# A change to a kernel

A Trainium2 kernel in Tile. Each change is traced through the code before it is run; then its result is given, and at the end why.

## The inputs

From the reference program:

~~~python
D_MODEL = 1024
BATCH = 1
SEQ = 1024
DEPTH = 2
CHUNK = 64
EPS = 1e-6
D_CONV = D_MODEL // 2
N_CONV_GROUPS = 4
CONV_WIDTH = 31
D_POOL = D_MODEL // 2
POOL_WINDOWS = (2, 4, 8, 16)
N_POOL_GROUPS = len(POOL_WINDOWS)
POOL_GROUP = D_POOL // N_POOL_GROUPS
HG_HEADS = 8
HG_DK = D_MODEL // HG_HEADS
HG_DV = HG_DK
D_HG = HG_HEADS * HG_DK
D_FF = -(-8 * D_MODEL // (3 * 256)) * 256
N_EVEN = (DEPTH + 1) // 2
N_ODD = DEPTH // 2
kernel_name = "hybrid_conformer_pool_hgrn2_trunk"
_drawn_inputs = setup_inputs
def setup_inputs(seed: int = 0) -> dict:
    key = jax.random.key(seed)
    ks = jax.random.split(key, 20)
    nrm = lambda k, shape, s: jax.random.normal(k, shape, jnp.float32) * s
    gain = lambda k, shape: 1.0 + 0.05 * jax.random.normal(k, shape, jnp.float32)
    d_in0 = 2 * D_CONV + D_POOL
    return {
        "x": jax.random.normal(ks[0], (BATCH, SEQ, D_MODEL), jnp.float32),
        "norm_mix_g": gain(ks[1], (DEPTH, D_MODEL)),
        "norm_ffn_g": gain(ks[2], (DEPTH, D_MODEL)),
        "final_g": gain(ks[3], (D_MODEL,)),
        "cp_w_in": nrm(ks[4], (N_EVEN, D_MODEL, d_in0), D_MODEL ** -0.5),
        "cp_dw_w": nrm(ks[5], (N_EVEN, CONV_WIDTH, D_CONV), CONV_WIDTH ** -0.5),
        "cp_dw_b": nrm(ks[6], (N_EVEN, D_CONV), 0.01),
        "cp_ln_g": gain(ks[7], (N_EVEN, D_CONV)),
        "cp_ln_b": nrm(ks[8], (N_EVEN, D_CONV), 0.01),
        "cp_pool_w": nrm(ks[9], (N_EVEN, N_POOL_GROUPS, POOL_GROUP, POOL_GROUP), POOL_GROUP ** -0.5),
        "cp_pool_scale": gain(ks[10], (N_EVEN, D_POOL)),
        "cp_w_out": nrm(ks[11], (N_EVEN, D_CONV + D_POOL, D_MODEL), (D_CONV + D_POOL) ** -0.5),
        "hg_w_in": nrm(ks[12], (N_ODD, D_MODEL, 4 * D_HG), D_MODEL ** -0.5),
        "hg_lb_logits": nrm(ks[13], (DEPTH, D_HG), 0.1),
        "hg_gn_g": gain(ks[14], (N_ODD, D_HG)),
        "hg_w_out": nrm(ks[15], (N_ODD, D_HG, D_MODEL), D_HG ** -0.5),
        "ffn_w1": nrm(ks[16], (DEPTH, D_MODEL, D_FF), D_MODEL ** -0.5),
        "ffn_w3": nrm(ks[17], (DEPTH, D_MODEL, D_FF), D_MODEL ** -0.5),
        "ffn_w2": nrm(ks[18], (DEPTH, D_FF, D_MODEL), D_FF ** -0.5),
    }
def setup_inputs(seed=0):
    import zlib
    import numpy as np
    out = dict(_drawn_inputs(seed))
    spreads = {}
    factors = {'cp_dw_b': 4.37, 'cp_ln_b': 8.0, 'hg_gn_g': 2.713}
    for name, (base, spread) in spreads.items():
        noise = np.random.default_rng([zlib.crc32(name.encode()), seed]).standard_normal(out[name].shape)
        drawn = base * np.exp(spread * noise) if base else spread * noise
        out[name] = __import__('jax').numpy.asarray(drawn.astype(out[name].dtype))
    for name, factor in factors.items():
        out[name] = (out[name] * factor).astype(out[name].dtype)
    return out
~~~

## The kernel

This version passes the check below. Parts that the changes do not touch are left out, as marked.

~~~python
from contextlib import ExitStack, nullcontext
import numpy as np
import concourse.bass as bass
import concourse.tile as tile
from concourse import mybir
from concourse._compat import with_exitstack
F32 = mybir.dt.float32
F32R = mybir.dt.float32r
I32 = mybir.dt.int32
U8 = mybir.dt.uint8
AF = mybir.ActivationFunctionType
ALU = mybir.AluOpType
AX = mybir.AxisListType
P = 128
T = 1024
D = 1024
KT = D // P
H = 512
NH = T // H
DCONV = 512
CW = 31
NC4 = DCONV // P
PAD = 32
HEADS = 8
EPS = 1e-6
PH = 4
PG = P // PH
PT = T // PH
PS = (CW - 2 + PH) // PH + 1
RSQRT_MAGIC = float(0x5F3759DF)
R_MIX, R_FFN, R_DWB, R_LNG, R_LNB, R_PSC, R_GN, R_LB, R_FIN, R_END = 0, 16, 32, 36, 40, 44, 48, 56, 72, 80
@with_exitstack
def trunk(ctx: ExitStack, tc: tile.TileContext, a, out):
    nc = tc.nc
    PSUM = bass.MemoryType.PSUM
    const = ctx.enter_context(tc.tile_pool(name="const", bufs=1))
    dram = ctx.enter_context(tc.tile_pool(name="dram", bufs=1, space=bass.MemoryType.DRAM))
    actp = ctx.enter_context(tc.tile_pool(name="actp", bufs=1))
    psg = ctx.enter_context(tc.tile_pool(name="psg", bufs=4, space=PSUM))
    psm = ctx.enter_context(tc.tile_pool(name="psm", bufs=4, space=PSUM))
    nacc = ctx.enter_context(tc.tile_pool(name="nacc", bufs=3))
    wpool = ctx.enter_context(tc.tile_pool(name="wpool", bufs=1))
    NACT, NRAW, NSPLIT = 72, 2, 3
    HI = 1_000_000
    def gbank(name):
        return psg.tile([P, H], F32, tag="g", name=name)
    def mbank(name):
        return psm.tile([P, H], F32, tag="m", name=name)
    def act(name):
        return actp.tile([P, H], F32R, tag="act", name=name, bufs=NACT)
    def f32(t):
        return t.bitcast(F32)
    ident = const.tile([P, P], F32, name="ident")
    prow = actp.tile([P, H], F32, tag="act", name="prow", bufs=NACT)[:R_END, :P]
    dwrow = actp.tile([P, H], F32, tag="act", name="dwrow", bufs=NACT)[:CW * NC4, :P]
    masks = const.tile([P, 9, 64], U8, name="masks")
# ... lines 57 to 60 left out
    ones_r = const.tile([P, P], F32R, name="ones")
    ones = f32(ones_r)
    nc.scalar.activation(ones_r, ident, AF.Identity, scale=0.0, bias=1.0)
    prm = const.tile([P, R_END], F32, name="prm")
    lb = const.tile([P, HEADS], F32, name="lb")
    oml = const.tile([P, HEADS], F32, name="oml")
    def setup_params():
        pt = mbank("pt_prm")
        nc.tensor.transpose(pt[:, :R_END], prow, ident[:R_END, :R_END])
        nc.vector.tensor_copy(prm, pt[:, :R_END])
    def setup_taps(dww):
        pw = mbank("pt_dww")
        nc.tensor.transpose(pw[:, :CW * NC4], dwrow, ident[:CW * NC4, :CW * NC4])
        nc.vector.tensor_copy(dww.rearrange("p j c -> p (j c)"), pw[:, :CW * NC4])
    def setup_lower_bounds():
        l0, l1 = prm[:, R_LB:R_LB + 8], prm[:, R_LB + 8:R_LB + 16]
        e = const.tile([P, 2, HEADS], F32, name="lb_e")
        m = const.tile([P, HEADS], F32, name="lb_m")
# ... lines 79 to 89 left out
    small = ctx.enter_context(tc.tile_pool(name="small", bufs=4))
    def rsqrt(v, n, name):
        y = small.tile([P, 8], F32, tag="rs_y", name=f"y_{name}")[:, :n]
        t = small.tile([P, 8], F32, tag="rs_t", name=f"t_{name}")[:, :n]
        nc.vector.tensor_scalar(y.bitcast(I32), v.bitcast(I32), -0.5, RSQRT_MAGIC, ALU.mult, ALU.add)
        for _ in range(3):
            nc.vector.scalar_tensor_tensor(t, y, -0.5, y, ALU.mult, ALU.mult)
            nc.vector.tensor_tensor(t, t, v, ALU.mult)
            nc.vector.scalar_tensor_tensor(y, t, 1.5, y, ALU.add, ALU.mult)
        return y
    def mean_rsqrt(ss, n, count, name):
        v = small.tile([P, 8], F32, tag="rs_v", name=f"v_{name}")[:, :n]
        nc.vector.tensor_scalar(v, ss, 1.0 / count, EPS, ALU.mult, ALU.add)
        return rsqrt(v, n, name)
    uid = [0]
    def load(src, shape, leng=None):
        uid[0] += 1
        i, n = uid[0], shape[0] * shape[1]
        raw = wpool.tile([P, 1024], F32, tag="wraw", name=f"wr{i}", bufs=NRAW)[:, :n]
        wh = wpool.tile([P, 1024], F32R, tag="wh", name=f"wh{i}", bufs=NSPLIT)[:, :n]
        wl = wpool.tile([P, 1024], F32R, tag="wl", name=f"wl{i}", bufs=NSPLIT)[:, :n]
        nc.sync.dma_start(out=raw.rearrange("p (a b) -> p a b", a=shape[0]), in_=src)
        nc.scalar.copy(wh, raw)
        (leng or nc.vector).tensor_tensor(wl, raw, f32(wh), ALU.subtract)
        v = lambda t: t.rearrange("p (a b) -> p a b", a=shape[0])
        return v(wh), v(wl)
    def cols(w, m0, nm=1, k0=0, nk=None):
        nk = nk or w.shape[0] // P
        return w[k0 * P:(k0 + nk) * P, m0 * P:(m0 + nm) * P].rearrange("(a p) b -> p a b", p=P), (nk, nm * P)
    last_product = []
    def gemm_steps(ps, w, mo, xs):
        wh, wl = w
        for k, (xh, xl) in enumerate(xs):
            lh, ll = wh[:, k, mo * P:(mo + 1) * P], wl[:, k, mo * P:(mo + 1) * P]
            with tc.issue_after(last_product[0]) if k == 0 and last_product else nullcontext():
                nc.tensor.matmul(ps, lh, xh, start=k == 0, stop=False)
            nc.tensor.matmul(ps, lh, xl, start=False, stop=False)
            mm = nc.tensor.matmul(ps, ll, xh, start=False, stop=k == len(xs) - 1)
            yield
        last_product[:] = [mm.ins]
    def gemm(*args):
        for _ in gemm_steps(*args):
            pass
    def split(src, name, scale=None):
        hi, lo = act(f"{name}h"), act(f"{name}l")
        if scale is None:
            nc.scalar.copy(hi, src)
            nc.vector.tensor_tensor(lo, src, f32(hi), ALU.subtract)
        else:
            nc.scalar.activation(hi, src, AF.Copy, scale=scale)
            nc.vector.scalar_tensor_tensor(lo, src, scale, f32(hi), ALU.mult, ALU.subtract)
        return hi, lo
    hd = [dram.tile([P, T], F32, name=f"hd{k}") for k in range(KT)]
    def staged(name):
        return actp.tile([P, H], F32, tag="act", name=name, bufs=NACT)
    def temp(name):
        return nacc.tile([P, H], F32, tag="tmp", name=name)
    def broadcast(y, name, bank=mbank):
        yh = small.tile([P, 4], F32R, tag="bc_h", name=f"yh_{name}")
        yl = small.tile([P, 4], F32, tag="bc_l", name=f"yl_{name}")
        nc.vector.tensor_copy(yh, y)
        nc.vector.tensor_tensor(yl, y, f32(yh), ALU.subtract)
        bc = bank(f"bc_{name}")
        for i, v in enumerate((f32(yh), yl)):
            dg = temp(f"dg{i}_{name}").bitcast(F32R)
            nc.vector.tensor_tensor(dg.rearrange("p (t q) -> p t q", q=P), ident.unsqueeze(1).to_broadcast([P, 4, P]),
                                    v.unsqueeze(2).to_broadcast([P, 4, P]), ALU.mult)
            nc.tensor.matmul(bc, ones_r, dg, start=i == 0, stop=i == 1)
        return bc
    class Norm:
        def __init__(self, name, grow, last=False):
            self.name, self.grow, self.last = name, grow, last
            self.acc = [None] * NH
            self.xs = [[None] * KT for _ in range(NH)]
        def squares(self, k, hf, h, t0=0, n=H):
            t = slice(t0, t0 + n)
            if k == 0:
                if t0 == 0:
                    self.acc[hf] = nacc.tile([P, H], F32, tag="nacc", name=f"nacc_{self.name}{hf}", bufs=2)
                nc.scalar.activation(self.acc[hf][:, t], h[:, t], AF.Square)
            else:
                sq = temp(f"sq_{self.name}{k}_{hf}_{t0}")[:, :n]
                nc.scalar.activation(sq, h[:, t], AF.Square)
                acc = self.acc[hf][:, t]
                (nc.vector if self.last else nc.gpsimd).tensor_tensor(acc, acc, sq, ALU.add)
        def gain(self, k):
            return prm[:, self.grow + k:self.grow + k + 1]
        def gather(self, k, hf, h, t0=0, n=H):
            self.squares(k, hf, h, t0, n)
            if self.last:
                self.xs[hf][k] = h
                nc.scalar.activation(h[:, t0:t0 + n], h[:, t0:t0 + n], AF.Copy, scale=self.gain(k))
            else:
                self.xs[hf][k] = split(h, f"hn_{self.name}{k}_{hf}", scale=self.gain(k))
        def rstd(self, hf, t0=0, n=H):
            nt = n // P
            ps = mbank(f"ss_{self.name}{hf}_{t0}")
            for t in range(nt):
                o = t0 + t * P
                nc.tensor.matmul(ps[:, t:t + 1], self.acc[hf][:, o:o + P], ones[:, 0:1], start=True, stop=True)
            return mean_rsqrt(ps[:, :nt], nt, D, f"{self.name}{hf}_{t0}")
        def rows(self, hf, y):
            ps = broadcast(y, f"{self.name}{hf}")
            bc = nacc.tile([P, H], F32, tag="nacc", name=f"bcs_{self.name}{hf}", bufs=2)
            nc.scalar.copy(bc, ps)
            return bc
    class PairNorm(Norm):
        def __init__(self, name, grow):
            super().__init__(name, grow)
            self.h = [[None] * KT for _ in range(NH)]
            self.ops = {z: [None] * (KT // 2) for z in ("b11", "b21", "b22", "t1", "t2", "t3", "t4")}
        def gather(self, k, hf, h, t0=0, n=H):
# ... lines 202 to 210 left out
            (h11, h21), (h12, h22) = (x[k - 1:k + 1] for x in self.h)
            t1 = temp(f"{nm}t1r_{i}")
            nc.vector.tensor_tensor(t1, h12, h11, ALU.subtract)
            nc.scalar.activation(t1, t1, AF.Copy, scale=ge)
            ops["t1"][i] = split(t1, f"{nm}t1_{i}")
            t2 = temp(f"{nm}t2r_{i}")
            nc.vector.scalar_tensor_tensor(t2, h22, go, t1, ALU.mult, ALU.subtract)
            ops["t2"][i] = split(t2, f"{nm}t2_{i}")
            t4 = temp(f"{nm}t4r_{i}")
            nc.vector.scalar_tensor_tensor(t4, h21, go, t2, ALU.mult, ALU.subtract)
            ops["t4"][i] = split(t4, f"{nm}t4_{i}")
            t3 = temp(f"{nm}t3r_{i}")
            nc.scalar.activation(t3, h12, AF.Copy, scale=ge)
            nc.vector.scalar_tensor_tensor(t3, h22, go, t3, ALU.mult, ALU.subtract)
            ops["t3"][i] = split(t3, f"{nm}t3_{i}")
            ops["b22"][i] = split(h22, f"{nm}b22_{i}", scale=go)
    def half(hf):
        return slice(hf * H, (hf + 1) * H)
    def accumulate(k, hf, ps, name):
        o = temp(f"ev_{name}{k}_{hf}")
        nc.scalar.copy(o, ps)
        nc.gpsimd.dma_start(out=hd[k][:, half(hf)], in_=o, accum_op=ALU.add)
    def fetch(k, hf, name):
        h = staged(f"h_{name}{k}_{hf}")
        nc.sync.dma_start(out=h, in_=hd[k][:, half(hf)])
        return h
    class Ahead:
        def __init__(self, name, order):
            self.name, self.order, self.got = name, list(order), {}
        def __call__(self, k, hf):
            i = self.order.index((k, hf))
            for kk in self.order[:i + 3]:
                if kk not in self.got:
                    self.got[kk] = fetch(*kk, self.name)
            return self.got[k, hf]
    def add_residual(h, ps, t0=0, n=H):
        nc.vector.tensor_tensor(h[:, t0:t0 + n], h[:, t0:t0 + n], ps, ALU.add)
    def put_back(k, hf, h):
        nc.scalar.dma_start(out=hd[k][:, half(hf)], in_=h)
    def layer0_mixer(norm_next):
        with tc.tile_pool(name="m0", bufs=2, reuse_waits="tile") as pool:
            xs = [[None] * KT for _ in range(NH)]
            rs, ys = [None] * NH, [None] * NH
            def load_x(hf):
                xt = []
                for t in range(4):
                    xt.append([staged(f"x{hf}_{t}_{i}") for i in range(2)])
                    for i in range(2):
                        nc.sync.dma_start(out=xt[t][i], in_=a["x"][0, hf * H + t * P:hf * H + (t + 1) * P, i * H:(i + 1) * H])
                return xt
            def squares(hf, xt):
                v = small.tile([P, 8], F32, tag="x_ss", name=f"x_ss{hf}", bufs=2)
                for t in range(4):
                    for i in range(2):
                        nc.scalar.activation(temp(f"xq{hf}_{t}_{i}"), xt[t][i], AF.Square,
                                             accum_out=v[:, 4 * i + t:4 * i + t + 1])
                return v
            def row_norms(hf, v):
                nc.vector.tensor_tensor(v[:, :4], v[:, :4], v[:, 4:], ALU.add)
                ys[hf] = mean_rsqrt(v[:, :4], 4, D, f"x{hf}")
                ps = broadcast(ys[hf], f"x{hf}")
                rs[hf] = nacc.tile([P, H], F32, tag="nacc", name=f"bcs_x{hf}", bufs=2)
                nc.scalar.copy(rs[hf], ps)
            def transpose_in(hf, xt, k, bank=mbank):
                ps = bank(f"xT{hf}_{k}")
                for t in range(4):
                    o = k % 4 * P
                    nc.tensor.transpose(ps[:, t * P:(t + 1) * P], xt[t][k // 4][:, o:o + P], ident)
                return ps
            def keep(hf, k, ps):
                xs[hf][k] = split(ps, f"hn0_{k}_{hf}", scale=prm[:, R_MIX + k:R_MIX + k + 1])
            def hold(hf, k, ps):
                h = temp(f"h0_{k}_{hf}")
                if k % 2:
                    nc.vector.tensor_copy(h, ps)
                else:
                    nc.scalar.copy(h, ps)
                put_back(k, hf, h)
            ats = [None] * NC4
            def glu_tile(c):
                if c < NC4 - 1:
                    at = pool.tile([P, PAD + T], F32, tag="a", name=f"a{c}", bufs=2)
                    nc.gpsimd.memset(at[:, :PAD], 0.0)
                else:
                    at = [staged(f"a{c}_{i}") for i in range(2)]
                ats[c] = at
                return at
            def glu(at, c, wv, wg, halves=range(NH)):
                pvs = []
                for hf in halves:
                    pv = gbank(f"av{c}_{hf}")
                    gemm(pv, wv, 0, xs[hf])
                    pvs.append(pv)
                for hf, pv in zip(halves, pvs):
                    pg = gbank(f"ag{c}_{hf}")
                    gemm(pg, wg, 0, xs[hf])
                    sg = temp(f"sg{c}_{hf}")
                    nc.vector.tensor_tensor(sg, pg, rs[hf], ALU.mult)
                    nc.scalar.activation(sg, sg, AF.Sigmoid)
                    if c < NC4 - 1:
                        o = at[:, PAD + hf * H:PAD + (hf + 1) * H]
                        nc.vector.tensor_tensor(o, pv, rs[hf], ALU.mult)
                        nc.vector.tensor_tensor(o, o, sg, ALU.mult)
                        continue
                    v = temp(f"av{c}_{hf}s")
                    nc.vector.tensor_tensor(v, pv, rs[hf], ALU.mult)
                    v, sg = (x.rearrange("p (t r) -> p t r", r=PH) for x in (v, sg))
                    for i in range(2):
                        o = at[i].rearrange("p (r t) -> p t r", r=2)[:, hf * PT // 2:(hf + 1) * PT // 2, :]
                        nc.vector.tensor_tensor(o, v[:, :, 2 * i:2 * i + 2], sg[:, :, 2 * i:2 * i + 2], ALU.mult)
            w_in = a["cp_w_in"][0]
            w_out = a["cp_w_out"][0]
            with tc.high_priority(offset=2 * HI):
                x0 = load_x(0)
                setup_params()
                dww = pool.tile([P, CW, NC4], F32, name="dww", bufs=1)
                setup_taps(dww)
                wv = load(*cols(w_in, 0), leng=nc.gpsimd)
                at = glu_tile(0)
                v0 = squares(0, x0)
                pend = [(0, k, transpose_in(0, x0, k, gbank if 3 < k < 7 else mbank)) for k in range(KT)]
                for p in pend:
                    keep(*p)
                wg = load(*cols(w_in, 4), leng=nc.gpsimd)
                x1 = load_x(1)
                for p in pend:
                    hold(*p)
                for k in range(KT):
                    ps = transpose_in(1, x1, k)
                    keep(1, k, ps)
                    hold(1, k, ps)
                row_norms(0, v0)
                glu(at, 0, wv, wg, [0])
                row_norms(1, squares(1, x1))
                glu(at, 0, wv, wg, [1])
            for i in range(0, 9, 5):
                m = min(5, 9 - i)
                mrow = staged(f"mrow{i}")[:, :m * 64]
                nc.sync.dma_start(out=mrow, in_=a["c_masks"][:, i * 64:(i + m) * 64])
                nc.gpsimd.tensor_copy(masks[:, i:i + m], mrow.rearrange("p (l t) -> p l t", t=64))
            band = pool.tile([P, 2, NC4, P], F32, name="band", bufs=1)
            nc.sync.dma_start(out=band, in_=a["c_band"].rearrange("p (b g t) -> p b g t", b=2, t=P))
            bprev = pool.tile([P, NC4, 16], F32, name="bprev", bufs=1)
            nc.sync.dma_start(out=bprev, in_=a["c_bprev"].rearrange("p (g t) -> p g t", t=16))
            ybuf = [[staged(f"y{c}_{hf}") for hf in range(NH)] for c in range(NC4)]
            def tap(at, j, t0, n):
                o = PAD - CW + 1 + j + t0
                return at[:, o:o + n]
            def conv(c, hf):
                acc, at, t0, n = ybuf[c][hf], ats[c], hf * H, H
                for j in range(CW):
                    if j == 0:
                        nc.vector.tensor_scalar(acc, tap(at, j, t0, n), dww[:, j, c:c + 1],
                                                prm[:, R_DWB + c:R_DWB + c + 1], ALU.mult, ALU.add)
                    else:
                        nc.vector.scalar_tensor_tensor(acc, tap(at, j, t0, n), dww[:, j, c:c + 1], acc,
                                                       ALU.mult, ALU.add)
            traw = pool.tile([P, PH * PS * PH], F32, name="traw", bufs=1)
            nc.sync.dma_start(out=traw, in_=a["conv_taps"])
            taps = [pool.tile([P, PH * PS * PH], F32, name=f"taps{z}", bufs=1) for z in "hl"]
            nc.scalar.copy(taps[0].bitcast(F32R), traw)
            nc.vector.tensor_tensor(taps[1], traw, taps[0], ALU.subtract)
            diag = pool.tile([P, PG], F32, name="diag", bufs=1)
# ... lines 374 to 377 left out
            def by_phase(c):
                xq = []
                for q in range(PH):
                    x = staged(f"cx{q}")[:, :PT + PS - 1]
                    nc.gpsimd.memset(x[:, :PS - 1], 0.0)
                    for r in range(PH):
                        nc.sync.dma_start(out=x[r * PG:(r + 1) * PG, PS - 1:],
                                          in_=ats[c][r // 2][q * PG:(q + 1) * PG, r % 2 * PT:(r % 2 + 1) * PT])
                    h, l = (act(f"cx{q}{z}")[:, :PT + PS - 1] for z in "hl")
                    nc.scalar.copy(h, x)
                    nc.vector.tensor_tensor(l, x, f32(h), ALU.subtract)
                    xq.append((h, l))
                return xq
            def conv_blocks(i, n):
                uid[0] += 1
                w = []
                for t, z in zip(taps, "hl"):
                    m = wpool.tile([P, 1024], F32R, tag=f"w{z}", name=f"cw{z}{i}", bufs=NSPLIT)[:, :n * P]
                    nc.gpsimd.tensor_tensor(
                        m.rearrange("p (a b) -> p a b", b=PG), diag.unsqueeze(1).to_broadcast([P, n * PH, PG]),
                        t[:, i * PH:(i + n) * PH].unsqueeze(2).to_broadcast([P, n * PH, PG]), ALU.mult)
                    w.append(m.rearrange("p (a b) -> p a b", b=P))
                return w
            def conv_by_phase(c, xq):
                bp = [staged(f"cb{i}") for i in range(2)]
                for i in range(PH * PS):
                    q, k = divmod(i, PS)
                    if k == 0 and q % 2 == 0:
                        ps = mbank(f"cp{q}")
                        yp = staged(f"cy{q}")
                    o = ps[:, q % 2 * PT:(q % 2 + 1) * PT]
                    if i % 8 == 0:
# ... lines 410 to 415 left out
                    if q % 2 and k == PS - 1:
                        nc.scalar.copy(yp, ps)
                        for qq in (q - 1, q):
                            for r in range(PH):
                                nc.sync.dma_start(out=bp[r // 2][qq * PG:(qq + 1) * PG, r % 2 * PT:(r % 2 + 1) * PT],
                                                  in_=yp[r * PG:(r + 1) * PG, qq % 2 * PT:(qq % 2 + 1) * PT])
                    if i % 8 == 7:
# ... lines 423 to 430 left out
            def project_a(c):
                with tc.high_priority(offset=HI):
                    wv, wg = load(*cols(w_in, c)), load(*cols(w_in, 4 + c))
                    glu(glu_tile(c), c, wv, wg)
# ... lines 435 to 442 left out
            with tc.high_priority(offset=HI):
# ... lines 444 to 446 left out
                def project_u(g, hf):
                    if hf == 0:
                        wu = load(*cols(w_in, 8 + g))
                        wp = pool.tile([P, P], F32, tag="wp", name=f"wp{g}", bufs=2)
                        nc.sync.dma_start(out=wp, in_=a["cp_pool_w"][0, g])
                        us["w"] = wu, wp
                    wu, wp = us["w"]
                    pu = gbank(f"u{g}_{hf}")
                    gemm(pu, wu, 0, xs[hf])
                    u = temp(f"u{g}_{hf}")
                    nc.scalar.copy(u, pu)
                    us[g, hf] = u, wp
                def map_u(g, hf):
                    u, wp = us[g, hf]
                    ps = mbank(f"uw{g}_{hf}")
                    for t in range(4):
                        nc.tensor.matmul(ps[:, t * P:(t + 1) * P], u[:, t * P:(t + 1) * P], wp, start=True, stop=True)
                    v = staged(f"v{g}_{hf}")
                    for t in range(4):
                        nc.scalar.activation(v[:, t * P:(t + 1) * P], ps[:, t * P:(t + 1) * P], AF.Copy,
                                             scale=ys[hf][:, t:t + 1])
                    vs[g, hf] = v
                def mean_u(g, hf):
                    v = vs[g, hf]
                    ps = mbank(f"um{g}_{hf}")
                    for t in range(4):
                        first = hf == 0 and t == 0
                        o = ps[:, t * P:(t + 1) * P]
                        nc.tensor.matmul(o, v[:, t * P:(t + 1) * P], band[:, 0 if first else 1, g], start=True, stop=first)
                        if not first:
                            pv = v[:, (t - 1) * P:t * P] if t else vs[g, 0][:, 3 * P:]
                            nc.tensor.matmul(o[:, :16], pv, bprev[:, g], start=False, stop=True)
                    ps_[hf][g] = split(ps, f"p{g}_{hf}", scale=prm[:, R_PSC + g:R_PSC + g + 1])
                cbp = conv_by_phase(NC4 - 1, xq)
                steps = [(g, hf) for g in range(NC4) for hf in range(NH)]
                for i in range(len(steps) + 2):
                    if i == C2_AT:
# ... lines 484 to 490 left out
                    if i >= 2:
                        mean_u(*steps[i - 2])
                for m2 in range(4):
                    wo = load(*cols(w_out, 2 * m2, 2, 4, 4))
                    for mo in range(2):
                        for hf in range(NH):
                            po = gbank(f"op{m2}_{mo}_{hf}")
                            gemm(po, wo, mo, ps_[hf])
                            accumulate(2 * m2 + mo, hf, po, "op")
            as_ = [[None] * NC4 for _ in range(NH)]
            for hf in range(NH):
                ysum = staged(f"ysum{hf}")
                nc.vector.tensor_tensor(ysum, ybuf[0][hf], ybuf[1][hf], ALU.add)
                nc.vector.tensor_tensor(ysum, ysum, ybuf[3][hf], ALU.add)
                conv(NC4 - 2, hf)
                with tc.high_priority(offset=HI + HI // 2):
                    mu = mbank(f"mu{hf}")
                    nc.vector.tensor_tensor(ysum, ysum, ybuf[2][hf], ALU.add)
                    nc.tensor.matmul(mu, ones, ysum, start=True, stop=True)
                    ss = mbank(f"lss{hf}")
                    sqs = []
                    for c in range(NC4):
                        nc.vector.scalar_tensor_tensor(ybuf[c][hf], mu, -1.0 / DCONV, ybuf[c][hf], ALU.mult, ALU.add)
                        sq = staged(f"lsq{hf}_{c}")
                        nc.scalar.activation(sq, ybuf[c][hf], AF.Square)
                        sqs.append(sq)
                        if c:
                            nc.vector.tensor_tensor(sqs[0], sqs[0], sq, ALU.add)
                    for t in range(4):
                        nc.tensor.matmul(ss[:, t:t + 1], sqs[0][:, t * P:(t + 1) * P], ones[:, 0:1], start=True, stop=True)
                    y = mean_rsqrt(ss[:, :4], 4, DCONV, f"ln{hf}")
                    bc = broadcast(y, f"ln{hf}")
                    for c in range(NC4):
                        t = temp(f"ly{hf}_{c}")
                        nc.vector.tensor_tensor(t, ybuf[c][hf], bc, ALU.mult)
                        nc.scalar.activation(t, t, AF.Silu, scale=prm[:, R_LNG + c:R_LNG + c + 1],
                                             bias=prm[:, R_LNB + c:R_LNB + c + 1])
                        as_[hf][c] = split(t, f"a{c}_{hf}")
            ahead = Ahead("oa", [(k, hf) for hf in range(NH) for k in range(KT)])
            for hf in range(NH):
                for m2 in range(4):
                    wo = load(*cols(w_out, 2 * m2, 2, 0, 4))
                    for mo in range(2):
                        h = ahead(2 * m2 + mo, hf)
                        po = gbank(f"oa{m2}_{mo}_{hf}")
                        gemm(po, wo, mo, as_[hf])
                        add_residual(h, po)
                        norm_next.gather(2 * m2 + mo, hf, h)
                        put_back(2 * m2 + mo, hf, h)
            setup_lower_bounds()
    BLOCKS = [2, 4, 4, 4, 4, 4]
    LAST_STEPS = (2, 4, 6)
    LAST_SPANS = [[(0, 0, H)], [(1, 0, H // 2)], [(1, H // 2, H // 2)]]
    def ffn(pool, layer, norm, norm_next, done=None):
        w1, w3, w2 = a["ffn_w1"][layer], a["ffn_w3"][layer], a["ffn_w2"][layer]
        nm = f"f{layer}"
        rs = [None] * NH
        hid = {}
        def wide(name):
            return pool.tile([P, T], F32, tag="su", name=name, bufs=3)
        class Up:
            def __init__(self, j, first=False, raw=None):
                self.j, self.nm, self.first = j, f"{nm}_{j}", first
                self.w, self.raw = {}, {}
                self.fetch("w1", w1, raw(f"{self.nm}w1") if raw else self.tile("wraw", "w1", NRAW))
                self.parts(self.cast(self.run(self.raw["w1"]), "a1"), 1, 2)
            def tile(self, tag, z, n):
                return wpool.tile([P, 1024], F32 if tag == "wraw" else F32R, tag=tag, name=f"{self.nm}{z}", bufs=n)
            def fetch(self, z, w, r):
                nc.sync.dma_start(out=r.rearrange("p (k b) -> p k b", b=P),
                                  in_=w[:, self.j * P:(self.j + 1) * P].rearrange("(k p) b -> p k b", p=P))
                self.raw[z] = r
            def run(self, r):
                return r.rearrange("p (k b) -> p k b", b=P)
            def cast(self, src, z, n=1024):
                h, l = (self.tile(f"w{x}", z + x, NSPLIT)[:, :n] for x in "hl")
                hv, lv = self.run(h), self.run(l)
                nc.scalar.copy(hv, src)
                nc.vector.tensor_tensor(lv, src, f32(hv), ALU.subtract)
                return hv, lv
            def parts(self, c, *products):
                for at, i in enumerate(products):
                    self.w[i] = tuple(t.rearrange("p (i two) b -> p two i b", two=2)[:, at] for t in c)
            def sums(self):
                self.fetch("w3", w3, self.tile("wraw", "w3", NRAW))
                x = pool.tile([P, 1024], F32, tag="s23", name=f"{self.nm}s23", bufs=1)
                xv = x.rearrange("p (two i b) -> p two i b", two=2, b=P)
                a1, a2 = (self.raw[z].rearrange("p (i two b) -> p two i b", two=2, b=P) for z in ("w1", "w3"))
                nc.gpsimd.tensor_tensor(xv[:, 1], a1[:, 0], a2[:, 0], ALU.subtract)
                nc.vector.tensor_tensor(a2[:, 0], a2[:, 0], a2[:, 1], ALU.add)
                nc.vector.tensor_tensor(xv[:, 0], a2[:, 0], a1[:, 0], ALU.subtract)
# ... lines 582 to 585 left out
                self.w[3] = self.cast(a1[:, 1], "s4", 512)
            def product(self, i):
                xs = norm.ops[("b11", "b21", "b22", "t4", "t1", "t2", "t3")[i - 1]]
                wh, wl = self.w[i]
                ps = (gbank if i % 2 else mbank)(f"{self.nm}p{i}")
                for k, (xh, xl) in enumerate(xs):
                    with tc.issue_after(last_product[0]) if k == 0 and last_product else nullcontext():
                        nc.tensor.matmul(ps, wh[:, k], xh, start=k == 0, stop=False)
                    nc.tensor.matmul(ps, wh[:, k], xl, start=False, stop=False)
                    mm = nc.tensor.matmul(ps, wl[:, k], xh, start=False, stop=k == len(xs) - 1)
                last_product[:] = [mm.ins]
                return ps
            def p1(self):
                self.r1 = (staged if self.first else temp)(f"{self.nm}p1")
                nc.scalar.copy(self.r1, self.product(1))
            def p2(self):
                if not self.first:
                    self.s = wide(f"{self.nm}s")
                self.c11 = staged(f"{self.nm}c11") if self.first else self.s[:, half(0)]
                nc.vector.tensor_tensor(self.c11, self.r1, self.product(2), ALU.add)
            def gate(self, hf, c):
                s, u = (x[:, half(hf)] for x in (self.s, self.u))
                nc.vector.tensor_tensor(s, c, rs[hf], ALU.mult)
                nc.scalar.activation(s, s, AF.Silu)
                nc.vector.tensor_tensor(u, u, rs[hf], ALU.mult)
                nc.vector.tensor_tensor(s, s, u, ALU.mult)
                hid.setdefault(self.j, []).append(split(s, f"{nm}g{self.j}_{hf}"))
            def rest(self, scales=lambda: None):
                if self.first:
                    self.s = wide(f"{self.nm}s")
                self.u = wide(f"{self.nm}u")
                u2, u3 = temp(f"{self.nm}u2"), temp(f"{self.nm}u3")
                l, r = half(0), half(1)
                nc.vector.tensor_tensor(u2, self.r1, self.product(6), ALU.add)
                nc.vector.tensor_tensor(u3, u2, self.product(7), ALU.add)
                nc.vector.tensor_tensor(self.u[:, l], u3, self.product(4), ALU.add)
                scales()
                self.gate(0, self.c11)
                p5 = self.product(5)
                nc.vector.tensor_tensor(u2, u2, p5, ALU.add)
                nc.vector.tensor_tensor(self.u[:, r], u3, p5, ALU.add)
                nc.vector.tensor_tensor(self.s[:, r], u2, self.product(3), ALU.add)
                self.gate(1, self.s[:, r])
        def norms(hf):
            rs[hf] = norm.rows(hf, norm.rstd(hf))
        def scales():
            for hf in range(NH):
                norms(hf)
        first = Up(0, True), Up(1, True, wide)
        for x in first:
            x.p1()
        first[0].sums()
        for x in first:
            x.p2()
        first[0].rest(scales)
        first[1].sums()
        first[1].rest()
        j0 = 0
        pending = iter(())
        for b, nb in enumerate(BLOCKS):
# ... lines 646 to 652 left out
            last = b == len(BLOCKS) - 1
            per = 8 // nb
            spans = [[(0, 0, H)], [(1, 0, H)]] if done is None else LAST_SPANS
            ahead = Ahead(nm, [(k, hf) for hf in range(NH) for k in range(KT)])
            def product(mg, mo, hf, w, t0=0, n=H):
                po = gbank(f"{nm}o{b}_{mg}_{mo}_{hf}_{t0}")[:, :n]
                gemm(po, w, mo, [tuple(x[:, t0:t0 + n] for x in xhl) for xhl in xs[hf]])
                return po
            def down(mg, hf, w, t0=0, n=H):
                for mo in range(per):
                    k = mg + mo
                    h = ahead(k, hf)
                    add_residual(h, product(mg, mo, hf, w, t0, n), t0, n)
                    if k in LAST_STEPS:
                        next(pending, None)
                    norm_next.gather(k, hf, h, t0, n)
                    if done is None:
                        put_back(k, hf, h)
            if not last:
                for mg in range(0, KT, per):
                    w = load(*cols(w2, mg, per, j0, nb))
                    for m2 in range(0, per, 2):
                        os = [wide(f"{nm}ev{b}_{mg + m2 + i}") for i in range(2)]
                        for hf in range(NH):
                            for i in range(2):
                                nc.scalar.copy(os[i][:, half(hf)], product(mg, m2 + i, hf, w))
                        for i in range(2):
                            nc.gpsimd.dma_start(out=hd[mg + m2 + i], in_=os[i], accum_op=ALU.add)
            else:
                for span in spans:
                    for mg in range(0, KT, per):
                        w = load(*cols(w2, mg, per, j0, nb))
                        for sp in span:
                            down(mg, sp[0], w, *sp[1:])
                    if done is not None:
                        for _ in pending:
                            pass
# ... lines 690 to 693 left out
    def hgrn(pool, norm, norm_next):
        w_in, w_out = a["hg_w_in"][0], a["hg_w_out"][0]
        xs = norm.xs
        rs, ys = [None] * NH, [None] * NH
        state = [None] * HEADS
        def tl(tag, name, bufs):
            if tag in "QKGV":
                return staged(name)
            return pool.tile([P, H], F32, tag=tag, name=name, bufs=bufs)
        BEFORE = {0: 7, 2: 4, 4: 5, 6: 3, "k": 2, "S": 2, "o": 1, "T": 10}
        OUT_AT = {3: (([0, 1], (0, 1)),), 7: (([2, 3], (0, 1)), ([4, 5], (0,)))}
        V = [[None] * NH for _ in range(HEADS)]
        def values(pair, hf):
# ... lines 707 to 710 left out
            for k in range(KT):
                if k % 4 == 0:
                    w = load(*cols(w_in, 16 + 2 * pair, 2, k, 4))
                wh, wl = (x[:, k % 4, :] for x in w)
                for t in range(4):
# ... lines 716 to 724 left out
            for t in range(4):
                for i, hd in enumerate(hds):
                    o = (t % 2 * 2 + i) * P
                    nc.scalar.activation(V[hd][hf][:, t * P:(t + 1) * P], ps[t // 2][:, o:o + P], AF.Copy,
                                         scale=ys[hf][:, t:t + 1])
        def project(hd, tiles):
            F, Q, K, G = tiles
# ... lines 732 to 734 left out
            def forget(hf):
                if hd == 0:
                    rs[hf] = norm.rows(hf, ys[hf])
                f = tl("F", f"F{hd}_{hf}", 2)
                nc.vector.tensor_tensor(f, pf[hf], rs[hf], ALU.mult)
                nc.scalar.activation(f, f, AF.Sigmoid)
                nc.vector.tensor_scalar(f, f, oml[:, hd:hd + 1], lb[:, hd:hd + 1], ALU.mult, ALU.add)
                k = tl("K", f"K{hd}_{hf}", 2)
                nc.vector.tensor_scalar(k, f, -1.0, 1.0, ALU.mult, ALU.add)
                F[hf], K[hf] = f, k
            w = load(*cols(w_in, 8 + hd))
            for hf in range(NH):
                pf[hf] = gbank(f"pf{hd}_{hf}")
                yield from gemm_steps(pf[hf], w, 0, xs[hf])
                if hd == 0:
                    ys[hf] = norm.rstd(hf)
                    if hf:
                        forget(0)
# ... lines 753 to 773 left out
        def recur(hd, hf, late, F, Q, K, G):
# ... lines 775 to 779 left out
            S = tl("S", f"S{nm}", 1)
# ... lines 781 to 784 left out
            for lv in range(0, 6, 2):
# ... lines 786 to 789 left out
                M = pool.tile([P, 3, H // 2], F32, tag="M", name=f"M{nm}_{lv}", bufs=1)
                m1 = M[:, 1].rearrange("p (b two n) -> p b two n", two=2, n=n)
                def mult(o, x, i):
                    nc.vector.tensor_tensor(o, x, t4[:, :, i:i + 1].to_broadcast([P, nb, x.shape[2]]), ALU.mult)
# ... lines 794 to 810 left out
                u2 = small.tile([P, 2 * nb], F32, tag=f"tot{lv}", name=f"tot{nm}_{lv}", bufs=1)
                nc.vector.tensor_tensor(u2, t2[:, :, 0], t2[:, :, 1], ALU.mult)
                u2 = u2.rearrange("p (b two) -> p b two", two=2)
                nt = small.tile([P, nb], F32, tag=f"tot{lv + 1}", name=f"tot{nm}_{lv + 1}", bufs=1)
# ... lines 815 to 836 left out
            nt = small.tile([P, 4], F32, tag="tot6", name=f"tot{nm}_6", bufs=2)
# ... lines 838 to 869 left out
            ss = small.tile([P, 4], F32, tag="oss", name=f"oss{nm}", bufs=2)
# ... lines 871 to 873 left out
            nc.vector.tensor_tensor(on.rearrange("p (c q) -> p c q", q=P), po.rearrange("p (c q) -> p c q", q=P),
                                    y.unsqueeze(2).to_broadcast([P, 4, P]), ALU.mult)
            def gate():
                pT = mbank(f"poT{nm}")
                for c in range(4):
                    nc.tensor.transpose(pT[:, ch[c]], on[:, ch[c]], ident)
                og = temp(f"og{nm}")
                nc.vector.scalar_tensor_tensor(og, pT, prm[:, R_GN + hd:R_GN + hd + 1], G, ALU.mult, ALU.mult)
                ogs[hf][hd] = split(og, f"og{nm}")
# ... lines 883 to 900 left out
        def new_tiles():
            return [[None] * NH for _ in range(4)]
        def filler(hd, tiles):
            if hd + 1 < HEADS:
                yield from project(hd + 1, tiles)
            for hds, halves in OUT_AT.get(hd, ()):
                yield from project_out(hds, halves)
        pr = new_tiles()
        for _ in project(0, pr):
            pass
        for hd in range(HEADS):
# ... lines 912 to 914 left out
            def advance(n):
                for _ in range(n):
                    next(fill, None)
                    for d in list(due):
                        d[0] -= 1
                        if d[0] <= 0:
                            due.remove(d)
                            d[1]()
# ... lines 923 to 933 left out
        for hds, hf in (([6, 7], 0), ([4, 5, 6, 7], 1)):
# ... lines 935 to 955 left out
    with tc.tile_pool(name="f0", bufs=1, reuse_waits="tile") as pool:
        ffn(pool, 0, n_f0, n_m1)
    with tc.tile_pool(name="m1", bufs=3, reuse_waits="tile") as pool:
        hgrn(pool, n_m1, n_f1)
    with tc.tile_pool(name="f1", bufs=1, reuse_waits="tile") as pool:
        ffn(pool, 1, n_f1, n_out, lambda *span: finish(n_out, *span))
def _level_masks():
    s, i = np.arange(P)[:, None], np.arange(64)
    m = np.zeros((P, 9, 64), np.float32)
    for lv in range(3):
        n = 4 ** lv
        t = (i // n) * 2 * n + n + i % n
        m[:, 3 * lv] = (s // (2 * n) == t // (2 * n)) & (s % (2 * n) < n)
        t = (i // (2 * n)) * 4 * n + 2 * n + i % (2 * n)
        same = s // (4 * n) == t // (4 * n)
        m[:, 3 * lv + 1] = same & (s % (4 * n) // n == 1)
        m[:, 3 * lv + 2] = same & (s % (4 * n) // n == 0)
    return m.reshape(P, 9 * 64)
def _bands():
    s, t = np.arange(P)[:, None], np.arange(P)[None, :]
    own, prev = np.zeros((P, 2, NC4, P)), np.zeros((P, NC4, 16))
    for g in range(NC4):
        w = 2 << g
        inside = (s <= t) & (s > t - w)
        own[:, 0, g] = inside / np.minimum(t + 1, w) - (s == t)
        own[:, 1, g] = inside / w - (s == t)
        prev[:, g] = (s - P > t - w)[:, :16] / w
    return own.reshape(P, -1).astype(np.float32), prev.reshape(P, -1).astype(np.float32)
def _conv_taps(w):
    m = np.zeros((PH, PG, PH, PS, PH), w.dtype)
    for r in range(PH):
        for k in range(PS):
            for o in range(PH):
                lag = PH * k + o - r
                if 0 <= lag < CW:
                    m[r, :, :, k, o] = w[CW - 1 - lag].reshape(PH, PG).T
    return m.reshape(P, PH * PS * PH)
_INS = ["x", "cp_w_in", "cp_dw_w", "cp_pool_w", "cp_w_out", "hg_w_in", "hg_w_out", "ffn_w1", "ffn_w3", "ffn_w2"]
_PARAMS = ["norm_mix_g", "norm_ffn_g", "cp_dw_b", "cp_ln_g", "cp_ln_b", "cp_pool_scale", "hg_gn_g", "hg_lb_logits",
           "final_g"]
def kernel(**inputs):
# ... lines 997 to 1006 left out
    for n, v in arrays.items():
        feed[f"in_{n}"] = v
        aps[n] = nc.dram_tensor(f"in_{n}", v.shape, mybir.dt.from_np(v.dtype), kind="ExternalInput").ap()
    out = nc.dram_tensor("out_0", (1, T, D), F32, kind="ExternalOutput").ap()
# ... lines 1011 to 1015 left out
~~~

## The check

Each version is built for the chip and then run in the instruction-level simulator with its race detector on. The run must end, and the outputs must be finite and agree with the reference within bounds. A version can fail by a data race, a semaphore race, a deadlock, NaN or inf, wrong values, a read of memory that it has not written, or a refusal by the build. The simulator fills memory that was never written with NaN and refuses most reads of bytes that still belong to an earlier tile. Tile gives a tile its slot at its first write; tiles of one tag take their slots in the order in which the code first writes them, while other ready work may be reordered; a deadlock over slots is found when the kernel is built. The race detector takes semaphore waits and drains, with what follows from them, as order. Queue order serves between TensorE's matmuls and transposes, except in the row-tile case below; on another engine it does not order a compute instruction's write after an earlier compute instruction's read, whatever the distance. It also counts as data races, when nothing orders them, two engines on one PSUM bank and 32-partition quadrant, reads included; two matmuls from different row tiles of one tiling mode into one bank and quadrant; and two Pool instructions in which different Q7 cores both read or both write the same 16 partitions, the cores being counted from each operand's start partition. A wait on an engine's compute instruction covers its earlier compute instructions. Most reads of SBUF or PSUM bytes last written under another tensor's name are refused, padding included.

## Change 1, to the kernel above

~~~diff
--- before.py
+++ after.py
@@ -144,14 +144,14 @@
         return actp.tile([P, H], F32, tag="act", name=name, bufs=NACT)
     def temp(name):
         return nacc.tile([P, H], F32, tag="tmp", name=name)
-    def broadcast(y, name, bank=mbank):
+    def broadcast(y, name, room):
         yh = small.tile([P, 4], F32R, tag="bc_h", name=f"yh_{name}")
         yl = small.tile([P, 4], F32, tag="bc_l", name=f"yl_{name}")
         nc.vector.tensor_copy(yh, y)
         nc.vector.tensor_tensor(yl, y, f32(yh), ALU.subtract)
-        bc = bank(f"bc_{name}")
+        bc = mbank(f"bc_{name}")
         for i, v in enumerate((f32(yh), yl)):
-            dg = temp(f"dg{i}_{name}").bitcast(F32R)
+            dg = room(f"dg{i}_{name}").bitcast(F32R)
             nc.vector.tensor_tensor(dg.rearrange("p (t q) -> p t q", q=P), ident.unsqueeze(1).to_broadcast([P, 4, P]),
                                     v.unsqueeze(2).to_broadcast([P, 4, P]), ALU.mult)
             nc.tensor.matmul(bc, ones_r, dg, start=i == 0, stop=i == 1)
@@ -189,7 +189,7 @@
                 nc.tensor.matmul(ps[:, t:t + 1], self.acc[hf][:, o:o + P], ones[:, 0:1], start=True, stop=True)
             return mean_rsqrt(ps[:, :nt], nt, D, f"{self.name}{hf}_{t0}")
         def rows(self, hf, y):
-            ps = broadcast(y, f"{self.name}{hf}")
+            ps = broadcast(y, f"{self.name}{hf}", staged)
             bc = nacc.tile([P, H], F32, tag="nacc", name=f"bcs_{self.name}{hf}", bufs=2)
             nc.scalar.copy(bc, ps)
             return bc
@@ -245,8 +245,8 @@
             return self.got[k, hf]
     def add_residual(h, ps, t0=0, n=H):
         nc.vector.tensor_tensor(h[:, t0:t0 + n], h[:, t0:t0 + n], ps, ALU.add)
-    def put_back(k, hf, h):
-        nc.scalar.dma_start(out=hd[k][:, half(hf)], in_=h)
+    def put_back(k, hf, h, eng=nc.scalar):
+        eng.dma_start(out=hd[k][:, half(hf)], in_=h)
     def layer0_mixer(norm_next):
         with tc.tile_pool(name="m0", bufs=2, reuse_waits="tile") as pool:
             xs = [[None] * KT for _ in range(NH)]
@@ -268,7 +268,7 @@
             def row_norms(hf, v):
                 nc.vector.tensor_tensor(v[:, :4], v[:, :4], v[:, 4:], ALU.add)
                 ys[hf] = mean_rsqrt(v[:, :4], 4, D, f"x{hf}")
-                ps = broadcast(ys[hf], f"x{hf}")
+                ps = broadcast(ys[hf], f"x{hf}", temp)
                 rs[hf] = nacc.tile([P, H], F32, tag="nacc", name=f"bcs_x{hf}", bufs=2)
                 nc.scalar.copy(rs[hf], ps)
             def transpose_in(hf, xt, k, bank=mbank):
@@ -280,13 +280,12 @@
             def keep(hf, k, ps):
                 xs[hf][k] = split(ps, f"hn0_{k}_{hf}", scale=prm[:, R_MIX + k:R_MIX + k + 1])
             def hold(hf, k, ps):
-                h = temp(f"h0_{k}_{hf}")
+                h = held[k, hf] = staged(f"h0_{k}_{hf}")
                 if k % 2:
                     nc.vector.tensor_copy(h, ps)
                 else:
                     nc.scalar.copy(h, ps)
-                put_back(k, hf, h)
-            ats = [None] * NC4
+            ats, held = [None] * NC4, {}
             def glu_tile(c):
                 if c < NC4 - 1:
                     at = pool.tile([P, PAD + T], F32, tag="a", name=f"a{c}", bufs=2)
@@ -329,10 +328,10 @@
                 at = glu_tile(0)
                 v0 = squares(0, x0)
                 pend = [(0, k, transpose_in(0, x0, k, gbank if 3 < k < 7 else mbank)) for k in range(KT)]
+                wg = load(*cols(w_in, 4), leng=nc.gpsimd)
+                x1 = load_x(1)
                 for p in pend:
                     keep(*p)
-                wg = load(*cols(w_in, 4), leng=nc.gpsimd)
-                x1 = load_x(1)
                 for p in pend:
                     hold(*p)
                 for k in range(KT):
@@ -343,6 +342,8 @@
                 glu(at, 0, wv, wg, [0])
                 row_norms(1, squares(1, x1))
                 glu(at, 0, wv, wg, [1])
+            for kk, h in held.items():
+                put_back(*kk, h, nc.sync)
             for i in range(0, 9, 5):
                 m = min(5, 9 - i)
                 mrow = staged(f"mrow{i}")[:, :m * 64]
@@ -519,9 +520,9 @@
                     for t in range(4):
                         nc.tensor.matmul(ss[:, t:t + 1], sqs[0][:, t * P:(t + 1) * P], ones[:, 0:1], start=True, stop=True)
                     y = mean_rsqrt(ss[:, :4], 4, DCONV, f"ln{hf}")
-                    bc = broadcast(y, f"ln{hf}")
+                    bc = broadcast(y, f"ln{hf}", staged)
                     for c in range(NC4):
-                        t = temp(f"ly{hf}_{c}")
+                        t = staged(f"ly{hf}_{c}")
                         nc.vector.tensor_tensor(t, ybuf[c][hf], bc, ALU.mult)
                         nc.scalar.activation(t, t, AF.Silu, scale=prm[:, R_LNG + c:R_LNG + c + 1],
                                              bias=prm[:, R_LNB + c:R_LNB + c + 1])
@@ -619,12 +620,15 @@
                 nc.vector.tensor_tensor(u2, self.r1, self.product(6), ALU.add)
                 nc.vector.tensor_tensor(u3, u2, self.product(7), ALU.add)
                 nc.vector.tensor_tensor(self.u[:, l], u3, self.product(4), ALU.add)
-                scales()
-                self.gate(0, self.c11)
+                if not self.first:
+                    self.gate(0, self.c11)
                 p5 = self.product(5)
                 nc.vector.tensor_tensor(u2, u2, p5, ALU.add)
                 nc.vector.tensor_tensor(self.u[:, r], u3, p5, ALU.add)
                 nc.vector.tensor_tensor(self.s[:, r], u2, self.product(3), ALU.add)
+                scales()
+                if self.first:
+                    self.gate(0, self.c11)
                 self.gate(1, self.s[:, r])
         def norms(hf):
             rs[hf] = norm.rows(hf, norm.rstd(hf))
@@ -671,13 +675,12 @@
             if not last:
                 for mg in range(0, KT, per):
                     w = load(*cols(w2, mg, per, j0, nb))
-                    for m2 in range(0, per, 2):
-                        os = [wide(f"{nm}ev{b}_{mg + m2 + i}") for i in range(2)]
-                        for hf in range(NH):
-                            for i in range(2):
-                                nc.scalar.copy(os[i][:, half(hf)], product(mg, m2 + i, hf, w))
-                        for i in range(2):
-                            nc.gpsimd.dma_start(out=hd[mg + m2 + i], in_=os[i], accum_op=ALU.add)
+                    os = [wide(f"{nm}ev{b}_{mg + i}") for i in range(per)]
+                    for hf in range(NH):
+                        for i in range(per):
+                            nc.scalar.copy(os[i][:, half(hf)], product(mg, i, hf, w))
+                    for i in range(per):
+                        nc.gpsimd.dma_start(out=hd[mg + i], in_=os[i], accum_op=ALU.add)
             else:
                 for span in spans:
                     for mg in range(0, KT, per):
~~~

### Trace

1. Hunks in order.
- `broadcast`: the `dg` tiles come from a `room` argument; the bank is always `mbank`.
- `Norm.rows`: `dg` moves from tag "tmp" (3 slots) to tag "act" (72 slots).
- `put_back`: gains an `eng` argument, default `nc.scalar`.
- `row_norms`: passes `temp`, as before.
- `hold`: `h` moves to "act", is kept in `held`, and is no longer stored at once.
- Start-up: `wg` and `load_x(1)` move ahead of the `keep` loop.
- Sixteen `put_back` DMAs on `nc.sync` after the priority block.
- Layer norm: `dg` and `ly` move to "act".
- `rest`: `scales()` and, for `first` Ups, `gate(0)` move after all products.
- Down projection: `os` holds `per` tiles of tag "su" (3 slots) at once instead of 2.

2. `broadcast` callers. Three printed calls are updated. `finish` is partly left out; a two-argument call there cannot be seen and is not assumed. `staged(...)` is F32 [128, 512] like `temp`, so `.bitcast(F32R)` gives the same operand. `dg` is written whole by `tensor_tensor` before the matmul reads it. In `rows` the tile `bcs` (tag "nacc", 2 slots) follows the reads of `acc` in `rstd`, an order the change keeps.

3. Tag "su" in the down projection. `BLOCKS = [2, 4, 4, 4, 4, 4]`, `per = 8 // nb`. Block 0 has nb = 2 and per = 4; blocks 1 to 4 have per = 2; block 5 is `last` and takes the other branch. The sum 22 matches D_FF = 2816 = 22 × 128. `wide` is `pool.tile([P, T], F32, tag="su", name=name, bufs=3)`.

4. The passing code for block 0, mg = 0: m2 = 0 makes two tiles, writes both halves, issues two DMAs; m2 = 2 repeats. At most two `os` tiles are unfinished, so a third slot or a released one is always reachable.

5. The new code for block 0, mg = 0, in code order of ScalarE copies:
- hf = 0: `os[0][:, 0:512]`, `os[1][:, 0:512]`, `os[2][:, 0:512]`, `os[3][:, 0:512]`
- hf = 1: `os[0][:, 512:1024]`, then `os[1]`, `os[2]`, `os[3]`
- then four `nc.gpsimd.dma_start(out=hd[mg + i], in_=os[i], accum_op=ALU.add)`.
The first three copies take slots 0, 1, 2 once the `s` and `u` tiles of the Ups are released. The copy into `os[3]` finds no slot. A slot frees only when `os[0]`, `os[1]` or `os[2]` has had its second half written and its DMA completed.

6. Can the hf = 1 copy into `os[0]` be moved ahead of the blocked one? It is not a first write, so tag order does not bar it. It reads `product(0, 0, 1, w)`, the fifth product. In `gemm_steps` the first matmul of each product sits under `tc.issue_after(last_product[0])`, so product 5 follows product 4 on TensorE. Product 4 itself needs only a "g" bank and the weights, not an "su" slot, so that edge does not block product 5.

7. Banks of tag "g": `psg` has `bufs=4`. Products 1, 2, 3 take banks, are copied out and release them. Product 4 takes a bank and holds it while its copy waits. Three banks remain. Product 5 takes one, its copy into `os[0][:, 512:1024]` is ready, and the DMA of `os[0]` follows on the GpSimd queue. Its completion releases slot 0, `os[3]` gets it, and product 4's bank is freed. This corrects step 5: the shortage resolves, provided ready work passes the blocked copy, which the check states for work other than first writes. Products 6 and 7 also resolve with banks to spare. At mg = 4, `os[4..7]` repeat the pattern with earlier slots draining through DMAs already issued; `w` of mg = 0 is released after product 8. For per = 2 the code equals the old m2 loop. Each DMA reads both halves, each written under that tile's name.

8. `rest` for `first[0]`. Old: `scales()` ran while `u2`, `u3` held two "tmp" slots and `dg` used the third. New: `scales()` comes later and uses "act". `gate(0, self.c11)` reads `rs[0]`, set by `scales()` just above it. It writes `self.s[:, l]` and reads `self.u[:, l]`, written at product 4. `self.s` is now first written at `self.s[:, r]`, after `self.u`. For `first[1]`, `scales` is the empty lambda and `rs` is set. For later Ups `gate(0)` stays early, with `c11 = self.s[:, half(0)]` from `p2`. Values are unchanged: `gate(0)` touches only left halves, the p5 and p3 lines only right halves.

9. "su" slots around the first Ups. `Up(1, True, wide)` takes one "su" slot for its raw w1, held until `first[1].sums()`, which follows `first[0].rest`. `first[0]` needs `u` and `s`: 1 + 2 = 3 slots, which fits. `first[1]` then needs two after those release. `sums` is partly left out.

10. Start-up reorder. `wv` and `wg` use "wraw" 2 of 2 and "wh"/"wl" 2 of 3. The eight transposes hold 5 "m" tiles (k = 0..3, 7) and 3 "g" tiles; k = 7 waits for k = 0, released after `keep` and `hold`. `hold(0)` now needs an "act" slot, first written after `x1` and the 16 `keep` tiles in code order. None of those needs a bank except `keep(k=7)`: its `hi` tile `hn0_7_0h` is written by `nc.scalar.copy`/`activation` from the k = 7 bank, and it shares tag "act".

11. Follow that chain. `pend` has `gbank if 3 < k < 7 else mbank`, so k = 0, 1, 2, 3, 7 use "m", with `psm` at `bufs=4`. The transpose for k = 7 needs a slot; `pt_prm` and `pt_dww` are long released, and `xT0_0..3` fill all four. `xT0_0` is read by `keep(0,0)` and `hold(0,0)`, so it releases only after `hold(0,0)`. Code order of first writes on "act": `hn0_0_0h`, ..., `hn0_7_0h`, `hn0_7_0l`, then `h0_0_0`, since `for p in pend: keep(*p)` precedes `for p in pend: hold(*p)`. So `h0_0_0` follows `hn0_7_0l`, which reads `xT0_7`, which needs an "m" slot, which needs one of `hold(0,0..3)`, each a later "act" first write. In the passing code `h` had tag "tmp" and could pass `keep(7)`; the change closes the ring. No free "act" slot breaks it, because the rule on that tag is order within the tag, not slot count.

12. Remaining places. "act" count at start-up: 2 + 8 + 8 + 16 + 8 = 42, then 24 for half 1, with `x0` releasing, within 72. The `nc.sync` stores to `hd` precede `accumulate`, ordered by Tile on the DRAM tiles. In the layer norm, `ly` tiles are short-lived; the live total there depends on lines left out.

13. Weighing. The `os` shortage of step 5 resolves by reordering, and would be a deadlock as well if it did not. The ring of step 11 lies in the first block and holds on every schedule under the stated first-write order. The forecast is a slot deadlock found at build.

Verdict before the run: it deadlocks (chance of passing: 14 in 100).

### Result

The version deadlocked.

~~~text
DeadlockException: Deadlock detected!
Tile a2_1183 (needed by I-1184, InstMemset from kernel.py::292) is waiting for a slot of tag 'a' of pool 'm0' (bufs=2); all of that tag's slots are held by a0_130, a1_650.
Tile xT0_7_184 (needed by I-185, InstMatmult from kernel.py::278) is waiting for a slot of tag 'm' of pool 'psm' (bufs=4); all of that tag's slots are held by xT0_0_149, xT0_1_154, xT0_2_159, xT0_3_164.
Tile wp2_1333 (needed by I-1334, InstDMACopy from kernel.py::452) is waiting for a slot of tag 'wp' of pool 'm0' (bufs=2); all of that tag's slots are held by wp0_998, wp1_1070.
Tile wh4_645 (needed by I-648, InstTensorCopy from kernel.py::112) is waiting for a slot of tag 'wh' of pool 'wpool' (bufs=3); all of that tag's slots are held by wh1_125, wh2_190, wh3_639.
Tile wr6_830 (needed by I-833, InstDMACopy from kernel.py::111) is waiting for a slot of tag 'wraw' of pool 'wpool' (bufs=2); all of that tag's slots are held by wr4_644, wr5_824.
If the tiles on a line above must be live at the same time, raise bufs= for their tag or give some of them another tag.
  line 1014, in kernel: with tile.TileContext(nc) as tc:
~~~

## Trying a fix

Step 11 found this ring: `xT0_7_184` waits for an "m" slot while `xT0_0_149`, `xT0_1_154`, `xT0_2_159` and `xT0_3_164` hold all four. A repair must place `h0_0_0`'s first "act" write before those of `keep(0, 7)`, with `h` still held in "act".

~~~diff
--- before.py
+++ after.py
@@ -333,5 +333,4 @@
                 for p in pend:
                     keep(*p)
-                for p in pend:
                     hold(*p)
                 for k in range(KT):
~~~

With one loop, `h0_0_0` follows only `hn0_0_0h` and `hn0_0_0l` among the new tiles, so `xT0_0` frees its bank before `keep(0, 7)` is due. The "act" count does not grow: 42 of 72 at that point. The remaining risk is a fault this ring hid: four `os` tiles over three "su" slots, which steps 6 and 7 resolve by later copies passing the blocked one, and "act" pressure in left-out lines. Passing is more likely than not. Chance of passing: 77 in 100.

The patched version passed the check.

The run confirms that the start-up ring is gone and that no fault which it hid trips the check; nothing was run on a chip. The patch cures the fault and keeps every hunk's aim, but on "act" each later `keep` now follows the earlier `hold`, so a later `keep` can no longer be ordered ahead of an earlier `hold`. "A repair must place" is too strong: `psg` has 4 slots and `pend` uses 3, so a "g" bank for k = 7 would also break the ring.

## Why change 1 failed

The check's description gives the deciding rule: tiles of one tag are first written in the order in which the code writes them. Free slots on "act" do not relax it. Before the change `h` in `hold` was a `temp` tile of tag "tmp", while `keep` writes "act" tiles through `split`, so `hold` of an early k could overtake `keep` of k = 7 and release its bank.

On a chip. The build stops while the instructions are being ordered, so no program exists and nothing reaches a chip.

The trace in hindsight. Step 11 decided it, and its account of the ring holds.

Step 10 is false in "None of those needs a bank except `keep(k=7)`": all eight `keep` calls read a PSUM bank, five "m" and three "g"; k = 7 alone reads one that has no slot yet. Step 5's "finds no slot" was a real shortage of 4 tiles on 3 slots, which step 7 closed.

The patched version differs from the failing one only in the start-up loop, so it keeps four `os` tiles on "su", the `rest` reorder and the "act" moves; its pass settles for the check that steps 7, 9 and 12 hide no deadlock. Steps 2, 9 and 12 rested on left-out lines; step 7 on reordering by the builder.

To carry over. When a change moves a tile to another pool tag, list that tag's first writes in code order and check whether the moved write is the reader that must free a slot, here a PSUM bank, for an earlier write of the same tag. This matters where the tag whose slots the reader frees, here "m", has more tiles than `bufs` allows, and the old tag of the moved tile let the reader overtake.
